# A change to a kernel

A Trainium2 kernel in raw Bass. Each change is traced through the code before it is run; then its result is given, and at the end why.

## The inputs

From the reference program:

~~~python
D_MODEL = 1024
BATCH = 1
SEQ = 1024
DEPTH = 1
N_MIXERS = 2
N_ATTN_LAYERS = (DEPTH + N_MIXERS - 1) // N_MIXERS
N_CONV_LAYERS = DEPTH // N_MIXERS
HEAD_DIM = 64
N_Q_HEADS = D_MODEL // HEAD_DIM
N_KV_HEADS = 4
GQA_GROUP = N_Q_HEADS // N_KV_HEADS
WINDOW = 128
Q_DIM = N_Q_HEADS * HEAD_DIM
KV_DIM = N_KV_HEADS * HEAD_DIM
QKV_DIM = Q_DIM + 2 * KV_DIM
NUM_BUCKETS = 32
MAX_EXACT = NUM_BUCKETS // 2
MAX_DISTANCE = 128
CONV_CHANNELS = D_MODEL
CONV_WIDTH = 31
N_EXPERTS = 32
TOP_K = 4
D_EXPERT = D_MODEL
SWIGLU_LIMIT = 7.0
SWIGLU_ALPHA = 1.702
EXPERT_BLOCK = 128
NORM_EPS = 1e-5
NEG_INF = -1e30
kernel_name = "hybrid_swa_conformer_moe_adaln"
_drawn_inputs = setup_inputs
def setup_inputs(seed: int = 0) -> dict:
    key = jax.random.key(seed)
    ks = jax.random.split(key, 32)
    D, E, F = D_MODEL, N_EXPERTS, D_EXPERT
    nrm = lambda k, shape, s: jax.random.normal(k, shape, jnp.float32) * s
    return {
        "x": nrm(ks[0], (BATCH, SEQ, D), 1.0),
        "c": nrm(ks[1], (BATCH, D), 1.0),
        "w_mod": nrm(ks[2], (DEPTH, D, 6 * D), 0.5 * D ** -0.5),
        "b_mod": nrm(ks[3], (DEPTH, 6 * D), 0.02),
        "norm_mix_g": 1.0 + nrm(ks[4], (DEPTH, D), 0.02),
        "norm_ffn_g": 1.0 + nrm(ks[5], (DEPTH, D), 0.02),
        "attn_w_qkv": nrm(ks[6], (N_ATTN_LAYERS, D, QKV_DIM), D ** -0.5),
        "attn_b_qkv": nrm(ks[7], (N_ATTN_LAYERS, QKV_DIM), 0.02),
        "attn_w_o": nrm(ks[8], (N_ATTN_LAYERS, Q_DIM, D), Q_DIM ** -0.5),
        "attn_b_o": nrm(ks[9], (N_ATTN_LAYERS, D), 0.02),
        "attn_sinks": nrm(ks[10], (N_ATTN_LAYERS, N_Q_HEADS), 0.5),
        "rel_bias_table": nrm(ks[11], (NUM_BUCKETS, N_Q_HEADS), 0.5),
        "conv_w_in": nrm(ks[12], (N_CONV_LAYERS, D, 2 * CONV_CHANNELS), D ** -0.5),
        "conv_b_in": nrm(ks[13], (N_CONV_LAYERS, 2 * CONV_CHANNELS), 0.02),
        "conv_w_dw": nrm(ks[14], (N_CONV_LAYERS, CONV_WIDTH, CONV_CHANNELS), CONV_WIDTH ** -0.5),
        "conv_b_dw": nrm(ks[15], (N_CONV_LAYERS, CONV_CHANNELS), 0.02),
        "conv_ln_g": 1.0 + nrm(ks[16], (N_CONV_LAYERS, CONV_CHANNELS), 0.02),
        "conv_ln_b": nrm(ks[17], (N_CONV_LAYERS, CONV_CHANNELS), 0.02),
        "conv_w_out": nrm(ks[18], (N_CONV_LAYERS, CONV_CHANNELS, D), CONV_CHANNELS ** -0.5),
        "conv_b_out": nrm(ks[19], (N_CONV_LAYERS, D), 0.02),
        "router_w": nrm(ks[20], (DEPTH, D, E), D ** -0.5),
        "router_b": nrm(ks[21], (DEPTH, E), 0.01),
        "moe_w_in": nrm(ks[22], (DEPTH, E, D, 2 * F), D ** -0.5),
        "moe_b_in": nrm(ks[23], (DEPTH, E, 2 * F), 0.02),
        "moe_w_out": nrm(ks[24], (DEPTH, E, F, D), F ** -0.5),
        "moe_b_out": nrm(ks[25], (DEPTH, E, D), 0.02),
        "final_norm_g": 1.0 + nrm(ks[26], (D,), 0.02),
    }
def setup_inputs(seed=0):
    import zlib
    import numpy as np
    out = dict(_drawn_inputs(seed))
    spreads = {}
    factors = {'norm_mix_g': 8.0,
     'norm_ffn_g': 3.404,
     'attn_b_qkv': 6.055,
     'attn_b_o': 5.728,
     'attn_sinks': 59.876,
     'router_b': 21.902,
     'moe_b_in': 8.0,
     'moe_b_out': 41.676,
     'final_norm_g': 7.717}
    for name, (base, spread) in spreads.items():
        noise = np.random.default_rng([zlib.crc32(name.encode()), seed]).standard_normal(out[name].shape)
        drawn = base * np.exp(spread * noise) if base else spread * noise
        out[name] = __import__('jax').numpy.asarray(drawn.astype(out[name].dtype))
    for name, factor in factors.items():
        out[name] = (out[name] * factor).astype(out[name].dtype)
    return out
~~~

## The kernel

This version passes the check below. Parts that the changes do not touch are left out, as marked.

~~~python
import numpy as np
import concourse.bass as bass
from concourse import mybir
from contextlib import ExitStack
P = 128
D = 1024
SEQ = 1024
KT = D // P
TT = SEQ // P
HD = 64
NQ, NKV, GRP = 16, 4, 4
QKV = 1536
NBUCKET = 32
E = 32
TOPK = 4
F = 1024
EPS = 1e-5
NEG = -1e30
UNITS = TT * NKV
RROW = 3 * P
ITEM = 256
NITEM = SEQ * TOPK // ITEM + E
WIDTHS = (128, 136, 144, 160, 176, 192, 224, 256)
NARROW = sum(w <= P for w in WIDTHS)
PIECE = 4096
NPIECE = 6
FIELDS = 5
NYG = 4
MCOLS = 512
NMOD = 6 * D // MCOLS
V_BMOD, V_GMIX, V_GFFN, V_BQKV, V_BO, V_N = 0, 48, 56, 64, 76, 84
def by_width(eng, width, body, first=0, end=None):
    end = len(WIDTHS) if end is None else end
    if end - first == 1:
        body(first)
        return
    mid = (first + end) // 2
    with eng.If(width < mid):
        by_width(eng, width, body, first, mid)
    with eng.Else():
        by_width(eng, width, body, mid, end)
def program(nc, x, c, w_mod, vecs, w_qkv, w_o, sinks, rel_table, router_w, router_b,
# ... lines 43 to 46 left out
    ALU = mybir.AluOpType
    ACT = mybir.ActivationFunctionType
    AX = mybir.AxisListType
    ctx = ExitStack()
    with ctx:
        def sb(name, shape, dt=f32):
            return ctx.enter_context(nc.sbuf_tensor(name, shape, dt))
        def sem(name):
            return ctx.enter_context(nc.semaphore(name))
        bias_rows_d = nc.dram_tensor("bias_rows_d", [NQ, P, RROW], f32).ap()
        xn_d = nc.dram_tensor("xn_d", [SEQ, D], f32).ap()
        list_d = nc.dram_tensor("list_d", [E * SEQ, 1], u32).ap()
        items_d = nc.dram_tensor("items_d", [NITEM + 1, FIELDS], i32).ap()
        y_d = nc.dram_tensor("y_d", [SEQ * TOPK + ITEM, D], f32).ap()
        ring = sb("ring", [P, NPIECE * PIECE])
        xr = sb("xr", [P, TT, D])
        U = sb("U", [P, 18432])
        def piece(p):
            return ring[:, p * PIECE:(p + 1) * PIECE]
# ... lines 66 to 96 left out
        xg = U[:, 4096:6144].rearrange("p (b n) -> p b n", b=2)
        xT = U[:, 6144:8192].rearrange("p (k n) -> p k n", k=KT)
        actT = U[:, 0:2048].rearrange("p (k n) -> p k n", k=KT)
        yT = U[:, 2048:4096].rearrange("p (k n) -> p k n", k=KT)
# ... lines 101 to 127 left out
        vecT = sb("vecT", [P, V_N])
        modT = sb("modT", [P, 48])
        cT = sb("cT", [P, KT])
        cS = sb("cS", [P, KT])
        cA = sb("cA", [P, KT])
        Am = sb("Am", [P, KT])
        Af = sb("Af", [P, KT])
        gbo = sb("gbo", [P, KT])
        bq8 = sb("bq8", [P, KT])
# ... lines 137 to 168 left out
        ps = ctx.enter_context(nc.psum_tensor("ps", [P, 8 * 512], f32))
        def bank(b, n=1):
            return ps[:, 512 * b:512 * (b + n)]
# ... lines 172 to 200 left out
        s_wl = [sem(f"piece_loaded{p}") for p in range(NPIECE)]
        s_idx = sem("ids_loaded"); s_g = sem("rows_gathered"); s_xtp = sem("rows_transposed"); s_xT = sem("xT_ready")
        s_mm = sem("step_product"); s_je = sem("up_evacuated"); s_gr = sem("glu_ready"); s_sg = sem("sigmoid_ready")
        s_act = sem("act_ready"); s_me = sem("down_evacuated"); s_ytp = sem("y_transposed"); s_ye = sem("y_evacuated")
        s_yst = sem("y_stored"); s_go = sem("gather_goes"); s_pego = sem("second_block_goes"); s_clear = sem("y_buffer_cleared")
        s_yd = sem("y_places_ready"); s_yg = [sem(f"y_gathered{b}") for b in range(NYG)]
# ... lines 207 to 212 left out
        def wait_group_evacuated(eng, n):
            if groups[n][0] == "v":
                eng.wait_ge(s_qv, by_dve.index(n) + 1)
            else:
                eng.wait_ge(s_qa, by_act.index(n) + 1)
        def o_start(t):
            return max(2 * KT + 2 * t, 4 * (t + 1) + 1)
# ... lines 220 to 227 left out
        STEPS = o_start(TT - 1) + 10
        def head_at(place):
            return 2 * (place % 2) + place // 2
        w_in_v = moe_w_in.rearrange("e (k p) (s q n) -> e q p k s n", p=P, s=2, n=256)
        w_out_v = moe_w_out.rearrange("e (k p) (q n) -> e q p k n", p=P, n=512)
        def load_pieces_of(eng, e, p):
            if p < 4:
                dst = piece(p).rearrange("p (k s n) -> p k s n", k=KT, s=2)
                for s in range(2):
                    last = eng.dma_start(dst[:, :, s, :], w_in_v[e, p, :, :, s, :] if isinstance(e, int)
                                         else w_in_v[bass.ds(e, 1), p, :, :, s, :].rearrange("o p k n -> (o p) k n"))
                    last.then_inc(s_wl[p], 16)
            else:
                dst = piece(p).rearrange("p (k n) -> p k n", k=KT)
                src = w_out_v[e, p - 4] if isinstance(e, int) else \
                    w_out_v[bass.ds(e, 1), p - 4].rearrange("o p k n -> (o p) k n")
                eng.dma_start(dst, src).then_inc(s_wl[p], 16)
        def y_parts(wide):
            return [(1, 0, 1), (1, 1, 1), (0, 0, 1), (0, 1, 1)] if wide else [(0, 0, 3), (0, 1, 1)]
        steps_to = [2, 4, 6, 8, 12, 16]
        block = ctx.enter_context(nc.Block())
# ... lines 249 to 253 left out
            def load_mod(n):
                earlier = [m for m in range(n) if stage_of[m] == stage_of[n]]
                if earlier:
                    sp.wait_ge(s_msum, earlier[-1] + 1)
                sp.dma_start(stages[stage_of[n]].rearrange("p (t n) -> p t n", t=KT), mod_v[n])\
                    .then_inc(s_mod[stage_of[n]], 16)
            def load_x(t):
                sp.dma_start(xr[:, t, :], x[t * P:(t + 1) * P, :]).then_inc(s_x[t], 16)
# ... lines 262 to 298 left out
            def store_normed(t):
                sp.wait_ge(s_xn2, t + 1)
                sp.dma_start(xn_d[t * P:(t + 1) * P, :], xn2[:, t % 2, :]).then_inc(s_xnd[t % 2], 16)
# ... lines 302 to 334 left out
        def _(pool):
            pc = [0]
            def link(ins):
                pc[0] += 1
                ins.then_inc(s_p, 1)
                pool.wait_ge(s_p, pc[0])
# ... lines 341 to 352 left out
            def rstd_of(first, n):
                link(pool.tensor_scalar(var[:, first:first + n], ss[:, first:first + n], 1.0 / D, EPS, ALU.mult, ALU.add))
                return pool.tensor_tensor(out=rstd[:, first:first + n], in0=var[:, first:first + n],
                                          in1=mhalf[:, 0:n], op=ALU.pow)
# ... lines 357 to 381 left out
            def load_ids(start):
                with nc.allow_non_contiguous_dma(reason="one id per partition"):
                    src = list_d[bass.ds(start, ITEM), :].rearrange("(b p) o -> p (b o)", p=P)
                    pool.dma_start(idx, src).then_inc(s_idx, 16)
            def gather_rows():
                for b in range(2):
                    pool.indirect_dma_start(out=xg[:, b, :], out_offset=None, in_=xn_d,
                                            in_offset=bass.IndirectOffsetOnAxis(ap=idx[:, b:b + 1], axis=0))\
                        .then_inc(s_g, 16)
            pool.wait_ge(s_clear, 1)
            pool.dma_start(y_d[0:1, 0:P], ysb[0:1, 0, 0:P]).then_inc(s_yst, 16)
# ... lines 393 to 397 left out
            with pool.Fori(0, NITEM) as i:
                with pool.If(i < n_items):
                    start = pool.value_load(items[:, bass.ds(i * FIELDS + FIELDS + 1, 1)], min_val=0, max_val=E * SEQ - ITEM)
                    width = pool.value_load(items[:, bass.ds(i * FIELDS + 2, 1)], min_val=0, max_val=len(WIDTHS) - 1)
                    pool.wait_ge(s_g, (i + 1) * 32)
                    load_ids(start)
                    pool.wait_ge(s_idx, (i + 2) * 16)
                    pool.wait_ge(s_xtp, (i + 1) * 4)
                    pool.sem_inc(s_go, 1)
                    gather_rows()
                    first = pool.value_load(items[:, bass.ds(i * FIELDS + 4, 1)], min_val=0, max_val=SEQ * TOPK)
                    row = y_d[bass.ds(first, ITEM), :].rearrange("(b p) n -> p b n", p=P)
                    with pool.If(width < NARROW):
                        pool.wait_ge(s_ye, i * 5 + 9)
                        pool.dma_start(row[:, 0, :], ysb[:, 0, :]).then_inc(s_yst, 16)
                    with pool.If(width >= NARROW):
                        pool.wait_ge(s_ye, i * 5 + 9)
                        pool.dma_start(row, ysb[:, :, :]).then_inc(s_yst, 16)
            pool.wait_ge(s_yst, (n_items + 1) * 16)
            pool.sem_inc(s_go, 1)
            pool.wait_ge(s_yd, 1)
            def gather_outputs(t):
                if t >= NYG:
                    pool.wait_ge(s_acc, t - NYG + 1)
                    pool.sem_inc(s_go, 1)
                for j in range(TOPK):
                    n = t * TOPK + j
                    pool.indirect_dma_start(out=yg[:, t % NYG, j, :], out_offset=None, in_=y_d[0:SEQ * TOPK, :],
                                            in_offset=bass.IndirectOffsetOnAxis(ap=ydest[:, n:n + 1], axis=0))\
                        .then_inc(s_yg[t % NYG], 16)
# ... lines 428 to 435 left out
        def _(act):
            ac = [0]
            def link(ins):
                ac[0] += 1
                ins.then_inc(s_a, 1)
                act.wait_ge(s_a, ac[0])
# ... lines 442 to 453 left out
            for t in range(TT + 1):
# ... lines 455 to 459 left out
                if t >= 1:
                    act.wait_ge(s_rstd, t)
                    act.activation(xn1[:, t - 1, :], xr[:, t - 1, :], ACT.Copy, scale=rstd[:, t - 1:t]).then_inc(s_xn, 1)
            act.wait_ge(s_coef, 1)
            for t in range(TT):
                act.wait_ge(s_xt, 2 * t + 1)
                for k in range(4):
                    last = act.activation(hT[:, k, t * P:(t + 1) * P], bank(2 * t % 4)[:, k * P:(k + 1) * P],
                                          ACT.Identity, scale=Am[:, k:k + 1], bias=modT[:, k:k + 1])
                last.then_inc(s_hta, 1)
            for n in by_act:
                kind, m, h = groups[n]
                act.wait_ge(s_qkv, n + 1)
                if kind == "k":
                    for z in range(2):
                        part = slice(64 * z, 64 * z + 64)
                        last = act.activation(kT[part, 2 * m + z, h * 512:h * 512 + 512], bank(n % 4)[part, :], ACT.Identity,
                                              bias=vecT[part, V_BQKV + 8 + m:V_BQKV + 9 + m])
                else:
                    if m == 0:
                        act.wait_ge(s_msum, NMOD)
                    last = act.activation(qT[:, 0, m, :], bank(n % 4), ACT.Identity, scale=0.125, bias=bq8[:, m:m + 1])
                last.then_inc(s_qa, 1)
            def probs_evacuate(u):
                act.wait_ge(s_ptr, u + 1)
                if u >= 2:
                    act.wait_ge(s_pv, u - 1)
                src = bank(4).rearrange("p (h k n) -> p h k n", h=2, k=2)
                dst = probsT[:, u % 2, 0:512].rearrange("p (h k n) -> p h k n", h=2, k=2)
                lo_k = 0 if u // NKV else 1
                act.activation(dst[:, :, lo_k:, :], src[:, :, lo_k:, :], ACT.Copy).then_inc(s_pta, 1)
            def heads_evacuate(u):
                b, g = u // NKV, u % NKV
                act.wait_ge(s_ot, u + 1)
                act.activation(attnT[:, 2 * g:2 * g + 2, b * P:(b + 1) * P],
                               bank(6)[:, 0:256].rearrange("p (m n) -> p m n", m=2), ACT.Copy).then_inc(s_at, 1)
            def exps(u):
                z = 0 if u // NKV else P
                act.wait_ge(s_nm, u + 1)
                for r in range(GRP):
                    act.activation(scores[:, u % 2, r, z:], scores[:, u % 2, r, z:], ACT.Exp,
                                   bias=negm[:, u % 2, r:r + 1], accum_out=rs[:, u % 2, r:r + 1])
                act.activation(es[:, u % 2, :], dsk[:, u % 2, :], ACT.Exp).then_inc(s_exp, 1)
            def squares2(t):
                act.wait_ge(s_x1, 2 * t + 2)
                if t:
                    act.wait_ge(s_sq2, t)
                act.activation(junk2, xr[:, t, :], ACT.Square, accum_out=ss[:, TT + t:TT + t + 1]).then_inc(s_sq2, 1)
            def h2_evacuate(t, h):
                act.wait_ge(s_x2, 2 * t + h + 1)
                if t >= 2 and h == 0:
                    act.wait_ge(s_lg, t - 1)
                for k in range(4 * h, 4 * h + 4):
                    last = act.activation(h2T[:, t % 2, k, :], bank(2)[:, (k % 4) * P:(k % 4 + 1) * P], ACT.Identity,
                                          scale=Af[:, k:k + 1], bias=modT[:, 24 + k:25 + k])
                last.then_inc(s_h2a, 1)
            exps(0)
            for u in range(STEPS):
                if 1 <= u <= UNITS:
                    probs_evacuate(u - 1)
                if u + 1 < UNITS:
                    exps(u + 1)
                if u - 1 in q_late:
                    m, z = q_late[u - 1]
                    act.wait_ge(s_qkv, len(groups) + u)
                    act.activation(qT[:, 1, m, z * 256:z * 256 + 256], bank(7)[:, 0:256], ACT.Identity, scale=0.125,
                                   bias=bq8[:, m:m + 1])\
                        .then_inc(s_qa, 1)
                if 2 <= u <= UNITS + 1:
                    heads_evacuate(u - 2)
                if u in normed:
                    squares2(normed[u])
                if u - 1 in x2_half:
                    h2_evacuate(*x2_half[u - 1])
            act.wait_ge(s_lv, 1)
            act.activation(gates[:, :, :], gates[:, :, :], ACT.Exp).then_inc(s_ge, 1)
            act.wait_ge(s_lg, TT)
            act.activation(yT[:, 7, 0:P], ident[:, :], ACT.Copy)
            act.activation(yT[:, 7, P:], ident[:, :], ACT.Copy).then_inc(s_me, 8)
            act.wait_ge(s_row, 16)
            n_items = act.value_load(nrow, min_val=1, max_val=NITEM)
            def item(i, n):
                for k in range(KT):
                    if k % 2 == 0:
                        act.wait_ge(s_xtp, i * 4 + k // 2 + 1)
                    act.activation(xT[:, k, 0:n], bank(4 + k // 2 % 2)[:, (k % 2) * 256:(k % 2) * 256 + n], ACT.Identity,
                                   scale=Af[:, k:k + 1], bias=modT[:, 24 + k:25 + k]).then_inc(s_xT, 1)
                for j in range(8):
                    act.wait_ge(s_gr, i * 8 + j + 1)
                    act.activation(sbuf_[:, j % 2, 0:n], gbuf[:, j % 2, 0:n], ACT.Sigmoid, scale=1.702)\
                        .then_inc(s_sg, 1)
                for m in range(8):
                    act.wait_ge(s_mm, i * 16 + 8 + m + 1)
                    act.activation(yT[:, m, 0:n], bank(m % 4)[:, 0:n], ACT.Identity, scale=modT[:, 40 + m:41 + m],
                                   bias=bias_now[:, 16 + m:17 + m]).then_inc(s_me, 1)
            with act.Fori(0, NITEM) as i:
                with act.If(i < n_items):
                    width = act.value_load(items[:, bass.ds(i * FIELDS + 2, 1)], min_val=0, max_val=len(WIDTHS) - 1)
                    by_width(act, width, lambda w: item(i, WIDTHS[w]))
            for t in range(TT):
                act.wait_ge(s_acc, t + 1)
                if t:
                    act.wait_ge(s_sq3, t)
                act.activation(junk3, xr[:, t, :], ACT.Square, accum_out=ss[:, 16 + t:17 + t]).then_inc(s_sq3, 1)
        @block.vector
        def _(dve):
            vc = [0]
            def link(ins):
                vc[0] += 1
                ins.then_inc(s_v, 1)
                dve.wait_ge(s_v, vc[0])
            dve.wait_ge(s_cs, 1)
            dve.tensor_tensor(out=cA[:, :], in0=cT[:, :], in1=cS[:, :], op=ALU.mult).then_inc(s_ca, 1)
            dve.wait_ge(s_ca, 1)
            dve.wait_ge(s_const, 1)
            dve.tensor_copy(p_f[:, :], p_i[:, :])
            link(dve.tensor_copy(e_f[:, :], e_i[:, :]))
            dve.tensor_scalar(e1k[:, :], e_f[:, :], float(SEQ), None, ALU.mult)
            dve.wait_ge(s_small, 112)
            dve.tensor_scalar(nsink[:, :].rearrange("p (g a r) -> p g a r", g=NKV, a=2),
                              sinkB[:, :].rearrange("p (g r a) -> p g a r", g=NKV, a=2), -1.0, None, ALU.mult)
            dve.wait_ge(s_vecT, 1)
            dve.tensor_scalar(bq8[:, :], vecT[:, V_BQKV:V_BQKV + 8], 0.125, None, ALU.mult)
            def mod_evacuate(n):
                dve.wait_ge(s_modmm, n + 1)
                dve.tensor_tensor(out=modT[:, 4 * n:4 * n + 4], in0=bank(6 + n % 2)[:, 4 * n:4 * n + 4],
                                  in1=vecT[:, 4 * n:4 * n + 4], op=ALU.add).then_inc(s_modT, 1)
                dve.wait_ge(s_modT, n + 1)
            def mod_sum_of(n):
                b = stage_of[n]
                dve.wait_ge(s_mod[b], 16 * (stage_of[:n].count(b) + 1))
                if n >= 2:
                    dve.wait_ge(s_modmm, n - 1)
                w = stages[b].rearrange("p (t n) -> p t n", t=KT)
                link(dve.tensor_scalar(mod_sum[:, n % 2, :], w[:, 0, :], cA[:, 0:1], None, ALU.mult))
                for t in range(1, KT):
                    ins = dve.scalar_tensor_tensor(out=mod_sum[:, n % 2, :], in0=w[:, t, :], scalar=cA[:, t:t + 1],
                                                   in1=mod_sum[:, n % 2, :], op0=ALU.mult, op1=ALU.add)
                    if t < KT - 1:
                        link(ins)
                    else:
                        ins.then_inc(s_msum, 1)
            for n in range(4):
                mod_sum_of(n)
                if n:
                    mod_evacuate(n - 1)
            mod_evacuate(3)
            link(dve.scalar_tensor_tensor(out=Am[:, :], in0=modT[:, 8:16], scalar=1.0,
                                          in1=vecT[:, V_GMIX:V_GMIX + 8], op0=ALU.add, op1=ALU.mult))
            dve.engine_nop().then_inc(s_coef, 1)
            for t in range(TT):
                dve.wait_ge(s_xt, 2 * t + 2)
                for k in range(4, 8):
                    last = dve.tensor_scalar(hT[:, k, t * P:(t + 1) * P], bank((2 * t + 1) % 4)[:, (k - 4) * P:(k - 3) * P],
                                             Am[:, k:k + 1], modT[:, k:k + 1], ALU.mult, ALU.add)
                last.then_inc(s_htv, 1)
            dve.wait_ge(s_R, 1)
            dve.tensor_tensor(out=rowsR, in0=bank(5)[0:NQ, 0:RROW], in1=fillR, op=ALU.add).then_inc(s_Rs, 1)
            mod_sum_of(4)
            mod_sum_of(5)
            for n, (kind, t, _) in enumerate(groups):
                if kind == "v":
                    dve.wait_ge(s_qkv, n + 1)
                    dve.tensor_tensor(out=vv[:, t, :], in0=bank(n % 4)[:, 0:256], in1=bvB[:, :], op=ALU.add)\
                        .then_inc(s_qv, 1)
                for piece_n in mod_after.get(n, ()):
                    mod_evacuate(piece_n)
                    if piece_n + 2 < NMOD:
                        mod_sum_of(piece_n + 2)
            dve.scalar_tensor_tensor(out=Af[:, :], in0=modT[:, 32:40], scalar=1.0,
                                     in1=vecT[:, V_GFFN:V_GFFN + 8], op0=ALU.add, op1=ALU.mult)
            link(dve.tensor_tensor(out=gbo[:, :], in0=modT[:, 16:24], in1=vecT[:, V_BO:V_BO + 8], op=ALU.mult))
            for n in range(2 * KT):
                k = n % KT
                col = modT[:, 16 + k:17 + k] if n < KT else gbo[:, k:k + 1]
                if n >= 2:
                    dve.wait_ge(s_bc, n - 1)
# ... lines 637 to 641 left out
            def scores_in(u):
                b, g = u // NKV, u % NKV
                z = 0 if b else P
                dve.wait_ge(s_sc, u + 1)
                if u >= 2:
# ... lines 647 to 656 left out
            def probs_out(u):
                lo_k = 0 if u // NKV else 1
                dve.wait_ge(s_ptr, u + 1)
                if u >= 2:
                    dve.wait_ge(s_pv, u - 1)
                src = bank(5).rearrange("p (h k n) -> p h k n", h=2, k=2)
                dst = probsT[:, u % 2, 512:1024].rearrange("p (h k n) -> p h k n", h=2, k=2)
                dve.tensor_copy(dst[:, :, lo_k:, :], src[:, :, lo_k:, :]).then_inc(s_ptv, 1)
                link(dve.tensor_tensor(out=den[:, u % 2, :], in0=rs[:, u % 2, :], in1=es[:, u % 2, :], op=ALU.add))
                dve.reciprocal(rec[:, u % 2, :], den[:, u % 2, :]).then_inc(s_rec, 1)
            def heads_out(u):
                dve.wait_ge(s_rec, u + 1)
                dve.wait_ge(s_pv, u + 1)
                if u >= 2:
                    dve.wait_ge(s_ot, u - 1)
                src = bank(6)[:, 0:256].rearrange("p (a r d) -> p a r d", a=2, r=2)
                dst = heads[:, u % 2, :].rearrange("p (r a d) -> p a r d", a=2, r=2)
                by = rec[:, u % 2, :].rearrange("p (a r o) -> p a r o", a=2, o=1).to_broadcast([P, 2, 2, HD])
                dve.tensor_tensor(out=dst, in0=src, in1=by, op=ALU.mult).then_inc(s_o, 1)
            def residual(t, h):
                cols = slice(h * 512, h * 512 + 512)
                dve.wait_ge(s_op, 2 * t + h + 1)
                dve.tensor_tensor(out=gated, in0=bank(7), in1=gmB[:, cols], op=ALU.mult).then_inc(s_gt, 1)
                dve.wait_ge(s_gt, 2 * t + h + 1)
                dve.wait_ge(s_xb, t + 1)
                dve.tensor_tensor(out=xr[:, t, cols], in0=xr[:, t, cols], in1=gated, op=ALU.add).then_inc(s_x1, 1)
            def norm2(t):
                dve.wait_ge(s_rstd2, t + 1)
                if t >= 2:
                    dve.wait_ge(s_x2, 2 * (t - 1))
                    dve.wait_ge(s_xnd[t % 2], 16 * (t // 2))
                dve.tensor_scalar(xn2[:, t % 2, :], xr[:, t, :], rstd[:, TT + t:TT + t + 1], None, ALU.mult)\
                    .then_inc(s_xn2, 1)
            def choose(t):
# ... lines 691 to 702 left out
                if t:
                    link(dve.tensor_tensor(out=macc[:, t, :], in0=macc[:, t - 1, :], in1=mask[:, t, :], op=ALU.add))
                else:
                    link(dve.tensor_copy(macc[:, 0, :], mask[:, 0, :]))
            def places(t):
                dve.wait_ge(s_rank, t + 1)
                link(dve.tensor_tensor(out=pos[:, :], in0=bank(3)[:, 0:E], in1=e1k[:, :], op=ALU.add))
                link(dve.tensor_tensor(out=ohp[:, :, :], in0=onehot[:, t, :, :],
                                       in1=pos[:, :].rearrange("p (o e) -> p o e", o=1).to_broadcast([P, TOPK, E]),
                                       op=ALU.mult))
                link(dve.tensor_reduce(out=destf[:, t * TOPK:(t + 1) * TOPK], in_=ohp[:, :, :], axis=AX.X, op=ALU.add))
                dve.tensor_copy(dest[:, t * TOPK:(t + 1) * TOPK], destf[:, t * TOPK:(t + 1) * TOPK]).then_inc(s_dest, 1)
# ... lines 715 to 733 left out
            link(dve.tensor_scalar(nb, cnt, 0.0, None, ALU.is_gt))
            for over in range(ITEM, SEQ, ITEM):
                link(dve.scalar_tensor_tensor(out=nb, in0=cnt, scalar=float(over), in1=nb, op0=ALU.is_gt, op1=ALU.add))
            link(dve.tensor_scalar(nb[:, 0:1], nb[:, 0:1], 1.0, None, ALU.max))
# ... lines 738 to 751 left out
            link(dve.scalar_tensor_tensor(out=mine, in0=ends, scalar=p_f[:, 0:1], in1=le, op0=ALU.is_gt, op1=ALU.mult))
            dve.scalar_tensor_tensor(out=lo[:, 12, :], in0=rel, scalar=float(ITEM), in1=e1k[:, :], op0=ALU.mult, op1=ALU.add)
            dve.scalar_tensor_tensor(out=lo[:, 13, :], in0=rel, scalar=float(ITEM), in1=ystarts, op0=ALU.mult, op1=ALU.add)
            link(dve.scalar_tensor_tensor(out=lo[:, 14, :], in0=rel, scalar=-float(ITEM), in1=cnt, op0=ALU.mult, op1=ALU.add))
            for col, src in ((0, e_f[:, :]), (1, lo[:, 12, :]), (4, lo[:, 13, :]), (2, lo[:, 14, :])):
                link(dve.scalar_tensor_tensor(out=junk, in0=mine, scalar=1.0, in1=src, op0=ALU.mult, op1=ALU.mult,
# ... lines 758 to 780 left out
            link(dve.tensor_tensor(out=biasT[:, :, 16:24], in0=bsrc[:, :, 16:24],
                                   in1=modT[:, 40:48].rearrange("p (o n) -> p o n", o=1).to_broadcast([P, E, 8]), op=ALU.mult))
            dve.engine_nop().then_inc(s_bT, 1)
            dve.wait_ge(s_ge, 1)
            link(dve.tensor_reduce(out=gsum, in_=gates[:, :, :], axis=AX.X, op=ALU.add))
            link(dve.reciprocal(gsum, gsum))
            link(dve.tensor_tensor(out=gates[:, :, :], in0=gates[:, :, :],
                                   in1=gsum.rearrange("p (t o) -> p t o", o=1).to_broadcast([P, TT, TOPK]), op=ALU.mult))
            dve.engine_nop().then_inc(s_ye, 3)
            dve.wait_ge(s_row, 16)
            n_items = dve.value_load(nrow, min_val=1, max_val=NITEM)
            before = vc[0]
            def last_tile_out(i):
                dve.wait_ge(s_ytp, i * 5 + 1)
                dve.tensor_copy(ysb[:, 1, 7 * P:], bank(7)[:, 0:P])
                dve.tensor_copy(ysb[:, 0, 7 * P:], bank(7)[:, 3 * P:4 * P]).then_inc(s_ye, 1)
            def item(i, e, n, wide):
                k = [0]
                per_item = 1 + 8
                def link_i(ins):
                    k[0] += 1
                    ins.then_inc(s_v, 1)
                    dve.wait_ge(s_v, i * per_item + (before + k[0]))
                last_tile_out(i)
                link_i(dve.tensor_copy(bias_now, biasT[:, bass.ds(e, 1), :].rearrange("p o n -> p (o n)")))
                def up(j):
                    dve.wait_ge(s_mm, i * 16 + j + 1)
                    dve.tensor_scalar(gbuf[:, j % 2, 0:n], bank(j % 4)[:, 0:n], bias_now[:, j:j + 1], 7.0,
                                      ALU.add, ALU.min).then_inc(s_gr, 1)
                    dve.tensor_scalar(lbuf[j % 3][:, 0:n], bank(j % 4)[:, 256:256 + n], bias_now[:, 8 + j:9 + j], -6.0,
                                      ALU.add, ALU.max).then_inc(s_je, 1)
                def activate(j):
                    dve.wait_ge(s_sg, i * 8 + j + 1)
                    link_i(dve.tensor_tensor(out=gsbuf[:, j % 2, 0:n], in0=gbuf[:, j % 2, 0:n],
                                             in1=sbuf_[:, j % 2, 0:n], op=ALU.mult))
                    dve.scalar_tensor_tensor(out=actT[:, j, 0:n], in0=lbuf[j % 3][:, 0:n], scalar=8.0,
                                             in1=gsbuf[:, j % 2, 0:n], op0=ALU.min, op1=ALU.mult).then_inc(s_act, 1)
                for j in range(9):
                    if j < 8:
                        up(j)
                    if j >= 1:
                        activate(j - 1)
                dve.wait_ge(s_yst, i * 16 + 16)
                so_far = 1
                for b, h, done in y_parts(wide):
                    rows = n - P if b else P
                    cols = 512 - h * P
                    so_far += done
                    dve.wait_ge(s_ytp, i * 5 + so_far)
                    dve.tensor_copy(ysb[0:rows, b, h * 512:h * 512 + cols], bank((4 if b else 6) + h)[0:rows, 0:cols])\
                        .then_inc(s_ye, done)
            with dve.Fori(0, NITEM) as i:
                with dve.If(i < n_items):
# ... lines 834 to 841 left out
            def link_last(ins):
                dc[0] += 1
                ins.then_inc(s_done, 1)
                dve.wait_ge(s_done, dc[0])
            def finish(t):
                dve.wait_ge(s_rstd3, t + 1)
                if t >= 2:
                    dve.wait_ge(s_st[t % 2], 16 * (t // 2))
                dve.scalar_tensor_tensor(out=outb[:, t % 2, :], in0=xr[:, t, :], scalar=rstd[:, 16 + t:17 + t],
                                         in1=fgB, op0=ALU.mult, op1=ALU.mult).then_inc(s_ob, 1)
            for t in range(TT + 1):
                if t < TT:
                    dve.wait_ge(s_yg[t % NYG], 64 * (t // NYG + 1))
                    for j in range(TOPK):
                        ins = dve.scalar_tensor_tensor(out=xr[:, t, :], in0=yg[:, t % NYG, j, :], scalar=gates[:, t, j:j + 1],
                                                       in1=xr[:, t, :], op0=ALU.mult, op1=ALU.add)
                        if j < TOPK - 1:
                            link_last(ins)
                        else:
                            ins.then_inc(s_acc, 1)
                if t >= 1:
                    finish(t - 1)
        @block.tensor
        def _(pe):
# ... lines 866 to 868 left out
            def mod_products(n):
                if n == 0:
                    pe.wait_ge(s_vecT, 1)
                elif n >= 2:
                    pe.wait_ge(s_modT, n - 1)
                pe.wait_ge(s_msum, n + 1)
                for q in range(4):
                    last = pe.matmul(bank(6 + n % 2)[:, 4 * n + q:4 * n + q + 1],
                                     mod_sum[:, n % 2, q * P:(q + 1) * P], ones[:, 0:1], start=True, stop=True)
                last.then_inc(s_modmm, 1)
# ... lines 879 to 882 left out
            for t in range(TT):
                pe.wait_ge(s_xn, t + 1)
                for h in range(2):
                    n = 2 * t + h
                    if n >= 4:
                        pe.wait_ge(s_htv if h else s_hta, (n - 4) // 2 + 1)
                    for k in range(4):
                        last = pe.transpose(bank(n % 4)[:, k * P:(k + 1) * P],
# ... lines 891 to 895 left out
            for n, (kind, m, h) in enumerate(groups):
# ... lines 897 to 900 left out
                for k in range(KT):
                    if kind == "v":
                        last = pe.matmul(bank(n % 4)[:, 0:256], hT[:, k, m * P:(m + 1) * P], wkv[:, k, 256:512],
                                         start=(k == 0), stop=(k == KT - 1))
                    else:
                        w = wq if kind == "q" else wkv
                        last = pe.matmul(bank(n % 4), w[:, k, m * P:(m + 1) * P], hT[:, k, h * 512:h * 512 + 512],
                                         start=(k == 0), stop=(k == KT - 1))
# ... lines 909 to 916 left out
            def scores_product(u):
                b, g = u // NKV, u % NKV
                if u >= 1:
                    pe.wait_ge(s_sadd, u)
                for place in range(GRP):
                    r = head_at(place)
                    part = slice(64 * (r % 2), 64 * (r % 2) + 64)
                    lo_c, lo_k = (0, (b - 1) * P) if b else (P, 0)
                    last = pe.matmul(bank(0, 2)[:, place * 256 + lo_c:place * 256 + 256],
                                     qT[part, b // 4, 2 * g + r // 2, b % 4 * P:(b % 4 + 1) * P], kT[part, g, lo_k:(b + 1) * P],
                                     start=True, stop=True)
                last.then_inc(s_sc, 1)
            def probs_transpose(u):
                pe.wait_ge(s_exp, u + 1)
                if u >= 1:
                    pe.wait_ge(s_pta, u)
                    pe.wait_ge(s_ptv, u)
                for place in range(GRP):
                    for kb in range(0 if u // NKV else 1, 2):
                        last = pe.transpose(bank(4, 2)[:, (place * 2 + kb) * P:(place * 2 + kb + 1) * P],
                                            scores[:, u % 2, place, kb * P:(kb + 1) * P], ident[:, :])
                last.then_inc(s_ptr, 1)
            def pv_product(u):
# ... lines 940 to 944 left out
                for place in range(GRP):
                    first = 0 if b else 1
                    for kb in range(first, 2):
                        last = pe.matmul(bank(6)[:, place * HD:(place + 1) * HD],
# ... lines 949 to 951 left out
            def heads_transpose(u):
                pe.wait_ge(s_o, u + 1)
                for z in range(2):
                    last = pe.transpose(bank(6)[:, z * P:(z + 1) * P], heads[:, u % 2, z * P:(z + 1) * P], ident[:, :])
                last.then_inc(s_ot, 1)
            pe.wait_ge(s_qa, len(by_act))
            pe.wait_ge(s_qv, len(by_dve))
            pe.wait_ge(s_kd, NKV * 16)
            pe.wait_ge(s_gB, 1)
            scores_product(0)
            scores_product(1)
            def o_product(t, h):
                if t == 0:
                    pe.wait_ge(s_wo[h], 16)
                pe.wait_ge(s_at, 4 * t + 4)
                if t or h:
                    pe.wait_ge(s_x1, 2 * t + h)
                else:
                    pe.wait_ge(s_qa, len(by_act) + 2 * KT)
                for k in range(KT):
                    last = pe.matmul(bank(7), attnT[:, k, t * P:(t + 1) * P], wo[:, k, h * 512:h * 512 + 512],
                                     start=(k == 0), stop=(k == KT - 1))
                last.then_inc(s_op, 1)
            def q_product(m, z):
                pe.wait_ge(s_qa, len(by_act) + 2 * m + z)
                for k in range(KT):
                    last = pe.matmul(bank(7)[:, 0:256], wq[:, k, m * P:(m + 1) * P], hT[:, k, 512 + z * 256:768 + z * 256],
                                     start=(k == 0), stop=(k == KT - 1))
                last.then_inc(s_qkv, 1)
            def xn2_transpose(t, h):
                pe.wait_ge(s_xn2, t + 1)
                if t or h:
                    pe.wait_ge(s_h2a, 2 * t + h)
                for k in range(4):
                    last = pe.transpose(bank(2)[:, k * P:(k + 1) * P],
                                        xn2[:, t % 2, (4 * h + k) * P:(4 * h + k + 1) * P], ident[:, :])
                last.then_inc(s_x2, 1)
            def logits(t):
                pe.wait_ge(s_h2a, 2 * t + 2)
                if t >= 1:
                    pe.wait_ge(s_dest, t)
                for k in range(KT):
                    last = pe.matmul(bank(3)[:, 0:E], h2T[:, t % 2, k, :], wr[:, k, :], start=(k == 0), stop=(k == KT - 1))
                last.then_inc(s_lg, 1)
            def ranks(t):
                pe.wait_ge(s_mask, t + 1)
                last = pe.matmul(bank(3)[:, 0:E], tri[:, :], mask[:, t, :], start=True, stop=(t == 0))
                if t:
                    last = pe.matmul(bank(3)[:, 0:E], ones[:, :], macc[:, t - 1, :], start=False, stop=True)
                last.then_inc(s_rank, 1)
            for u in range(STEPS):
                if u < UNITS:
                    probs_transpose(u)
                if 1 <= u <= UNITS:
                    pv_product(u - 1)
                if u + 2 < UNITS:
                    scores_product(u + 2)
                if u in q_late:
                    q_product(*q_late[u])
                if u in o_half:
                    o_product(*o_half[u])
                if u in x2_half:
                    xn2_transpose(*x2_half[u])
                if u in logit_at:
                    logits(logit_at[u])
                if u in rank_at:
                    ranks(rank_at[u])
                if 1 <= u <= UNITS:
                    heads_transpose(u - 1)
            pe.wait_ge(s_dest, TT)
            pe.matmul(bank(3)[:, 64:64 + E], ones[:, :], macc[:, TT - 1, :], start=True, stop=True).then_inc(s_cnt, 1)
            pe.wait_ge(s_brow, 16)
            for r in range(6):
                last = pe.transpose(bank(0, 2)[:, r * P:(r + 1) * P], brow[:, r, :], ident[:, :])
            last.then_inc(s_bt, 1)
            def rows_transpose(i, n, kp):
                if kp == 0:
                    pe.wait_ge(s_g, i * 32 + 32)
                    pe.wait_ge(s_ye, i * 5 + 1)
                elif kp >= 2:
                    pe.wait_ge(s_xT, i * 8 + 2 * (kp - 1))
                for k in range(2):
                    for b in range(2 if n > P else 1):
                        rows = min(n - b * P, P)
                        at = k * 256 + b * P
                        last = pe.transpose(bank(4 + kp % 2)[:, at:at + rows],
                                            xg[0:rows, b, (2 * kp + k) * P:(2 * kp + k + 1) * P], ident[0:rows, 0:rows])
                last.then_inc(s_xtp, 1)
            def last_tile_transpose(i):
                pe.wait_ge(s_me, i * 8 + 8)
                pe.wait_ge(s_ye, i * 5 + 3)
                pe.transpose(bank(7)[:, 0:P], yT[:, 7, P:2 * P], ident[:, :])
                pe.transpose(bank(7)[:, 3 * P:4 * P], yT[:, 7, 0:P], ident[:, :]).then_inc(s_ytp, 1)
            pe.wait_ge(s_bT, 1)
            pe.wait_ge(s_row, 16)
            n_items = pe.value_load(nrow, min_val=1, max_val=NITEM)
            def item(i, n, wide):
                rows_transpose(i, n, 0)
                rows_transpose(i, n, 1)
                last_tile_transpose(i)
                pe.wait_ge(s_wl[0], i * 32 + 32)
                def up_product(j, s, k):
                    w = piece(j // 2).rearrange("p (k s n) -> p k s n", k=KT, s=2)
                    return pe.matmul(bank(j % 4)[:, s * 256:s * 256 + n], w[:, k, s, (j % 2) * P:(j % 2 + 1) * P],
                                     xT[:, k, 0:n], start=(k == 0), stop=(k == KT - 1))
                for k in range(KT):
                    if k in (2, 4):
                        rows_transpose(i, n, k // 2 + 1)
                    pe.wait_ge(s_xT, i * 8 + k + 1)
                    for j in range(4):
                        if k == 0 and j == 2:
                            pe.wait_ge(s_wl[1], i * 32 + 32)
                        up_product(j, 0, k)
                for j in range(8):
                    if j >= 4:
                        if j % 2 == 0:
                            pe.wait_ge(s_wl[j // 2], i * 32 + 32)
                        pe.wait_ge(s_je, i * 8 + j - 3)
                        for k in range(KT):
                            up_product(j, 0, k)
                    for k in range(KT):
                        last = up_product(j, 1, k)
                    last.then_inc(s_mm, 1)
                for m in range(8):
                    if m % 4 == 0:
                        pe.wait_ge(s_wl[4 + m // 4], i * 16 + 16)
                    if m < 4:
                        pe.wait_ge(s_je, i * 8 + m + 5)
                    else:
                        pe.wait_ge(s_me, i * 8 + m + 5)
                    w = piece(4 + m // 4).rearrange("p (k n) -> p k n", k=KT)
                    for k in range(KT):
                        if m == 0:
                            pe.wait_ge(s_act, i * 8 + k + 1)
                        last = pe.matmul(bank(m % 4)[:, 0:n], w[:, k, (m % 4) * P:(m % 4 + 1) * P], actT[:, k, 0:n],
                                         start=(k == 0), stop=(k == KT - 1))
                    last.then_inc(s_mm, 1)
                pe.wait_ge(s_me, i * 8 + 15)
                if wide:
                    pe.sem_inc(s_pego, 1)
                for b, h, done in y_parts(wide):
                    rows = n - P if b else P
                    for m in range(4 * h, 4 + 3 * h):
                        last = pe.transpose(bank((4 if b else 6) + h)[0:rows, (m % 4) * P:(m % 4 + 1) * P],
                                            yT[:, m, b * P:b * P + rows], ident[:, :])
                    last.then_inc(s_ytp, done)
            with pe.Fori(0, NITEM) as i:
                with pe.If(i < n_items):
                    width = pe.value_load(items[:, bass.ds(i * FIELDS + 2, 1)], min_val=0, max_val=len(WIDTHS) - 1)
                    by_width(pe, width, lambda w: item(i, WIDTHS[w], w >= NARROW))
                    with pe.If(i >= n_items - 1):
                        last_tile_transpose(i + 1)
def relative_constants():
    r = np.arange(RROW)
    dist = 2 * P - 1 - r
    n = np.maximum(dist, 0)
    exact = NBUCKET // 2
    large = exact + (np.log(np.maximum(n, 1) / exact) / np.log(P / exact) * (NBUCKET - exact) + 1e-9).astype(np.int64)
    bucket = np.where(n < exact, n, np.minimum(large, NBUCKET - 1))
    inside = (dist >= 0) & (dist < P)
    rows = ((bucket[None, :] == np.arange(NBUCKET)[:, None]) & inside[None, :]).astype(np.float32)
    fill = np.where(inside, np.float32(0), np.float32(NEG)).astype(np.float32)
    return rows, np.broadcast_to(fill, (NQ, RROW)).copy()
def kernel(x, c, w_mod, b_mod, norm_mix_g, norm_ffn_g, attn_w_qkv, attn_b_qkv, attn_w_o, attn_b_o,
           attn_sinks, rel_bias_table, conv_w_in, conv_b_in, conv_w_dw, conv_b_dw, conv_ln_g, conv_ln_b,
           conv_w_out, conv_b_out, router_w, router_b, moe_w_in, moe_b_in, moe_w_out, moe_b_out,
           final_norm_g):
    import concourse.bacc as _bacc
    from concourse.bass_utils import run_bass_kernel_spmd as _run
    def rows(*vectors):
        return np.concatenate([np.asarray(v).reshape(-1, P) for v in vectors], axis=0)
    bucket_rows, window_fill = relative_constants()
    ins = {
        "x": np.asarray(x)[0], "c": np.asarray(c), "w_mod": np.asarray(w_mod)[0],
        "vecs": rows(b_mod, norm_mix_g, norm_ffn_g, attn_b_qkv, attn_b_o),
        "w_qkv": np.asarray(attn_w_qkv)[0], "w_o": np.asarray(attn_w_o)[0],
        "sinks": np.asarray(attn_sinks)[0], "rel_table": np.asarray(rel_bias_table),
        "router_w": np.asarray(router_w)[0], "router_b": np.asarray(router_b)[0],
        "moe_w_in": np.asarray(moe_w_in)[0],
        "moe_b": np.concatenate([np.asarray(moe_b_in)[0].reshape(E, 16, P), np.asarray(moe_b_out)[0].reshape(E, 8, P)],
                                axis=1).reshape(E * 24, P),
        "moe_w_out": np.asarray(moe_w_out)[0], "final_g": np.asarray(final_norm_g),
        "bucket_rows": bucket_rows, "window_fill": window_fill,
    }
    nc = _bacc.Bacc("TRN2", target_bir_lowering=False, num_devices=1)
    arrays, args = {}, []
    for name, a in ins.items():
        a = np.ascontiguousarray(a)
        arrays[f"in_{name}"] = a
        args.append(nc.dram_tensor(f"in_{name}", a.shape, mybir.dt.from_np(a.dtype), kind="ExternalInput").ap())
    args.append(nc.dram_tensor("out_0", (SEQ, D), mybir.dt.float32, kind="ExternalOutput").ap())
    program(nc, *args)
    r = _run(nc, [arrays], core_ids=[0])
    return r.results[0]["out_0"].reshape(1, SEQ, D)
~~~

## The check

Each version is built for the chip and then run in the instruction-level simulator with its race detector on. The run must end, and the outputs must be finite and agree with the reference within bounds. A version can fail by a data race, a semaphore race, a deadlock, NaN or inf, wrong values, a read of memory that it has not written, or a refusal by the build. The simulator fills memory that was never written with NaN and refuses most reads of bytes that still belong to an earlier tile.

## Change 1, to the kernel above

~~~diff
--- before.py
+++ after.py
@@ -533,17 +533,20 @@
                     h2_evacuate(*x2_half[u - 1])
             act.wait_ge(s_lv, 1)
             act.activation(gates[:, :, :], gates[:, :, :], ACT.Exp).then_inc(s_ge, 1)
+            def rows_evacuate(n, ks, done):
+                for k in ks:
+                    if k % 2 == 0:
+                        act.wait_ge(s_xtp, done + (k - ks[0]) // 2 + 1)
+                    act.activation(xT[:, k, 0:n], bank(4 + k // 2 % 2)[:, (k % 2) * 256:(k % 2) * 256 + n], ACT.Identity,
+                                   scale=Af[:, k:k + 1], bias=modT[:, 24 + k:25 + k]).then_inc(s_xT, 1)
             act.wait_ge(s_lg, TT)
             act.activation(yT[:, 7, 0:P], ident[:, :], ACT.Copy)
             act.activation(yT[:, 7, P:], ident[:, :], ACT.Copy).then_inc(s_me, 8)
+            rows_evacuate(ITEM, range(4), 0)
             act.wait_ge(s_row, 16)
             n_items = act.value_load(nrow, min_val=1, max_val=NITEM)
             def item(i, n):
-                for k in range(KT):
-                    if k % 2 == 0:
-                        act.wait_ge(s_xtp, i * 4 + k // 2 + 1)
-                    act.activation(xT[:, k, 0:n], bank(4 + k // 2 % 2)[:, (k % 2) * 256:(k % 2) * 256 + n], ACT.Identity,
-                                   scale=Af[:, k:k + 1], bias=modT[:, 24 + k:25 + k]).then_inc(s_xT, 1)
+                rows_evacuate(n, range(4, 8), i * 4 + 2)
                 for j in range(8):
                     act.wait_ge(s_gr, i * 8 + j + 1)
                     act.activation(sbuf_[:, j % 2, 0:n], gbuf[:, j % 2, 0:n], ACT.Sigmoid, scale=1.702)\
@@ -552,6 +555,8 @@
                     act.wait_ge(s_mm, i * 16 + 8 + m + 1)
                     act.activation(yT[:, m, 0:n], bank(m % 4)[:, 0:n], ACT.Identity, scale=modT[:, 40 + m:41 + m],
                                    bias=bias_now[:, 16 + m:17 + m]).then_inc(s_me, 1)
+                    if m == 4:
+                        rows_evacuate(ITEM, range(4), i * 4 + 4)
             with act.Fori(0, NITEM) as i:
                 with act.If(i < n_items):
                     width = act.value_load(items[:, bass.ds(i * FIELDS + 2, 1)], min_val=0, max_val=len(WIDTHS) - 1)
@@ -1024,12 +1029,7 @@
             for r in range(6):
                 last = pe.transpose(bank(0, 2)[:, r * P:(r + 1) * P], brow[:, r, :], ident[:, :])
             last.then_inc(s_bt, 1)
-            def rows_transpose(i, n, kp):
-                if kp == 0:
-                    pe.wait_ge(s_g, i * 32 + 32)
-                    pe.wait_ge(s_ye, i * 5 + 1)
-                elif kp >= 2:
-                    pe.wait_ge(s_xT, i * 8 + 2 * (kp - 1))
+            def rows_transpose(n, kp):
                 for k in range(2):
                     for b in range(2 if n > P else 1):
                         rows = min(n - b * P, P)
@@ -1043,25 +1043,33 @@
                 pe.transpose(bank(7)[:, 0:P], yT[:, 7, P:2 * P], ident[:, :])
                 pe.transpose(bank(7)[:, 3 * P:4 * P], yT[:, 7, 0:P], ident[:, :]).then_inc(s_ytp, 1)
             pe.wait_ge(s_bT, 1)
+            pe.wait_ge(s_g, 32)
+            rows_transpose(ITEM, 0)
+            rows_transpose(ITEM, 1)
             pe.wait_ge(s_row, 16)
             n_items = pe.value_load(nrow, min_val=1, max_val=NITEM)
             def item(i, n, wide):
-                rows_transpose(i, n, 0)
-                rows_transpose(i, n, 1)
-                last_tile_transpose(i)
                 pe.wait_ge(s_wl[0], i * 32 + 32)
                 def up_product(j, s, k):
                     w = piece(j // 2).rearrange("p (k s n) -> p k s n", k=KT, s=2)
                     return pe.matmul(bank(j % 4)[:, s * 256:s * 256 + n], w[:, k, s, (j % 2) * P:(j % 2 + 1) * P],
                                      xT[:, k, 0:n], start=(k == 0), stop=(k == KT - 1))
                 for k in range(KT):
-                    if k in (2, 4):
-                        rows_transpose(i, n, k // 2 + 1)
                     pe.wait_ge(s_xT, i * 8 + k + 1)
                     for j in range(4):
                         if k == 0 and j == 2:
                             pe.wait_ge(s_wl[1], i * 32 + 32)
+                        if k == 0 and j == 3:
+                            pe.wait_ge(s_me, i * 8 + 8)
                         up_product(j, 0, k)
+                    if k in (1, 2):
+                        if k == 1:
+                            pe.wait_ge(s_ye, i * 5 + 1)
+                        else:
+                            pe.wait_ge(s_xT, i * 8 + 4)
+                        rows_transpose(n, k + 1)
+                    if k == 2:
+                        last_tile_transpose(i)
                 for j in range(8):
                     if j >= 4:
                         if j % 2 == 0:
@@ -1086,6 +1094,10 @@
                         last = pe.matmul(bank(m % 4)[:, 0:n], w[:, k, (m % 4) * P:(m % 4 + 1) * P], actT[:, k, 0:n],
                                          start=(k == 0), stop=(k == KT - 1))
                     last.then_inc(s_mm, 1)
+                    if m == 4:
+                        pe.wait_ge(s_g, i * 32 + 64)
+                        rows_transpose(ITEM, 0)
+                        rows_transpose(ITEM, 1)
                 pe.wait_ge(s_me, i * 8 + 15)
                 if wide:
                     pe.sem_inc(s_pego, 1)
~~~

### Trace

1. The hunks, in order.
- ACT, before the loop: new `rows_evacuate(n, ks, done)`, and a call `rows_evacuate(ITEM, range(4), 0)`. It reads banks 4 and 5, writes `xT[:, 0:4, 0:256]`, waits on `s_xtp`, increments `s_xT`.
- ACT `item`: the head now evacuates only k = 4..7, with `done = i*4+2`.
- ACT `item`, after m == 4: evacuates k = 0..3 of the next item at width 256, with `done = i*4+4`.
- PE `rows_transpose`: loses its waits on `s_g`, `s_ye` and `s_xT`.
- PE, before the loop: `wait_ge(s_g, 32)`, then transposes kp 0 and 1 at width 256.
- PE `item`: kp 2 moves after k == 1, kp 3 and `last_tile_transpose` after k == 2. New waits on `s_me`, `s_ye`, `s_xT`.
- PE `item`, after m == 4: `wait_ge(s_g, i*32+64)`, then kp 0 and 1 of the next item into banks 4 and 5.

2. Counts. `s_xtp` is 2 before the loop. Item i adds kp 2 (4i+3), kp 3 (4i+4) and the next item's kp 0, 1 (4i+5, 4i+6). ACT's head waits `done + (k-4)//2 + 1`, which is 4i+3 and 4i+4. Its tail waits 4i+5 and 4i+6. For i = 0 the waits are 1, 2, then 3, 4, 5, 6; for i = 10 they are 43 to 46. `s_xT` is 4 before the loop; item i brings it to 8i+8 with k = 4..7 and 8i+12 with the tail. PE's `wait_ge(s_xT, i*8+k+1)` therefore still names column group k of item i. The counts agree.

3. Can the new waits form a cycle? Pool runs `wait_ge(s_xtp, (i+1)*4)` and then `gather_rows()`. The value 4i+4 is kp 3 of item i, issued early in the item, so `s_g` reaches 32i+64 without needing PE's later work. Pool's previous trip waits `s_ye >= 5(i-1)+9 = 5i+4`, which is `last_tile_out(i)`: the count starts at 3, so item 0 gives 4 and its parts give 8. That needs `last_tile_transpose(i)`, issued after k == 2, before the `s_g` wait. On the last trip pool still gathers, so the final tail wait is met. DVE's `up(0)` waits `s_mm`, which comes after `last_tile_transpose(i)` on PE. The lines of the first gather (393 to 397) are left out. No cycle shows in the printed lines.

4. Does the gather overwrite `xg` while PE reads it? The gather for item i+1 follows `s_xtp >= 4i+4`, attached to the last transpose of kp 3. The Trainium skill, TensorE: Matmul & The Clock Gate, states that matmuls complete in program order, so kp 0..3 of item i are done. The tail's transposes read `xg` after `s_g >= 32i+64`, and the gather after that waits 4(i+1)+4. `gather_rows` fills both blocks `b`, so all 256 rows are written before the width-256 read.

5. The write of `xT[:, 0:4]` in ACT's tail against PE's up products of item i: ACT has waited `s_mm >= 16i+13` for m = 4, and that increment follows every up product on PE. `xT` is `U[6144:8192]`, apart from `actT` and `yT`. The write of k = 4..7 in item i+1 follows ACT's `s_mm >= 16i+16`. Both are closed by `s_mm`.

6. Up products into banks 0..3 at k == 0 of item i lost the `s_me >= 8i+8` wait that `last_tile_transpose` held. The previous item waited `s_me >= 8(i-1)+15 = 8i+7`, covering m = 0..6, so banks 0, 1, 2 are free. Bank 3, read for m = 7, is guarded by the new `wait_ge(s_me, i*8+8)` at j == 3.

7. kp 2 and kp 3 into banks 4 and 5. kp 2 follows `s_xT >= 8i+2` (ACT's k = 0, 1 reads of bank 4) and `s_ye >= 5i+1`. After a wide item i-1 the parts give 5i (bank 4), 5i+1 (bank 5), 5i+2, 5i+3. So 5i+1 covers DVE's reads of both banks. kp 3 follows `s_xT >= 8i+4`. The tail's kp 0, 1 follow `s_xT >= 8i+8`, waited at k = 7. These writes are ordered.

8. The y transposes of a wide item. `NARROW` is 1, so any n above 128 is wide. `y_parts(True)` begins `(1,0,1), (1,1,1)`, and PE writes `bank((4 if b else 6) + h)`: bank 4, then bank 5. Between the tail's transposes and these writes ACT reads the same banks for k = 0..3 of item i+1 and signals only `s_xT` (8i+9..8i+12). Does PE wait for those reads? The printed waits between are those of m = 5..7 (`s_me >= 8i+10..8i+12`) and `wait_ge(s_me, i*8+15)`. `s_me` starts at 8, so m gives 8i+9+m, and 8i+15 is m = 6. On ACT, m = 5 and m = 6 are issued after the four reads. The Trainium skill, PSUM — Partial Sum Buffer, states that ScalarE's queue is strict FIFO and that an increment attached to an engine instruction fires on its completion. The reads are two to five instructions ahead of m = 6 in that queue. That gives an order through a later instruction of the same engine, not a wait on `s_xT`. Completion order on ScalarE is not stated there, so this is the weakest link, but no overlap follows from the printed lines.

9. DVE's reads of banks 4 and 5 wait `s_ytp >= 5i+2, 5i+3`, after the y transposes, so they come after ACT's reads by the same chain. The next ACT reads of bank 4 wait `s_xtp >= 4(i+1)+3`, behind PE's `s_ye` wait. `sem_inc(s_pego, 1)` is unchanged.

10. `last_tile_transpose(i)` keeps `s_me >= 8i+8` and `s_ye >= 5i+3`, covering `yT[:, 7]` and bank 7. ACT's next write of `yT[:, 7]` waits `s_mm >= 16i+16`, later on PE. ACT's write of `yT[:, m]` in item i+1 follows `s_mm` past the y transposes.

11. Before the loop. PE writes banks 4 and 5 after `s_bT` and `s_g >= 32`. The removed `s_ye >= 1` for i = 0 was met by DVE's nop of 3 after the gates. Earlier readers of those banks include `probs_evacuate` and `probs_out`, long finished: `pe.wait_ge(s_dest, TT)` and the `s_h2a` waits follow them on DVE and ACT. ACT's `xT` write stands after `s_lg >= TT`, as before, and now ahead of `s_row`. It waits `s_xtp >= 1`, hence `s_bT` and the gather. The other views of `U[6144:8192]` are in lines left out. `Af` and `modT` were already read by `h2_evacuate`.

12. Extra columns. For n = 128 or 136, columns n..255 of `xT[:, 0:4]` hold transposed gathered rows, all written by PE at width 256, and matmuls read only `0:n`. Are those rows finite? They come from `xn_d` by ids in `list_d`; how entries past a count are filled is left out, including those for the trip after the last item. The same gather ran before the change, but rows past n were not read by an engine. The transpose mixes no values across columns into `0:n`, and rows of `xn_d` are all stored. After the last tail no engine waits on `s_xT`; the gathers into `yg` follow `s_yst`, which follows ACT's m = 7.

13. Weighing. Counts match, no cycle appears, and each removed wait has a replacement. The riskiest new access is ACT's read of banks 4 and 5 in the tail against the wide y transposes, closed by `pe.wait_ge(s_me, i * 8 + 15)`. The second risk is the contents of the padding rows. The forecast is a pass; if it fails, a race on bank 4 is the likeliest form.

Verdict before the run: it passes the check (chance of passing: 70 in 100).

### Result

The version passed the check.

## Why change 1 passed

A near version failed with a data race:

~~~text
PsumBankConflict: PSUM bank conflict (core 0): PE WRITE(ps) and the earlier Activation READ(ps) both use PSUM bank 5, partitions 0-31, and nothing orders them: the earlier instruction is Activation instruction #392 and engine PE is only synchronized with Activation instructions through #391.
Prior Instruction I-1369 : ACT Activation out=[dt.float32@U_set+6912:[[18432, 128], [1, 256]]] in=[dt.float32@ps_set+2816:[[4096, 128], [1, 256]], dt.float32@modT_set+27:[[48, 128], [1, 1]], dt.float32@Af_set+3:[[8, 128], [1, 1]], 0] func=ActivationFunctionType.Identity  update:S[xT_ready]++1
[cut]
~~~

From that version to this one:

~~~diff
--- before.py
+++ after.py
@@ -1066,4 +1066,6 @@
                         if k == 1:
                             pe.wait_ge(s_ye, i * 5 + 1)
+                        else:
+                            pe.wait_ge(s_xT, i * 8 + 4)
                         rows_transpose(n, k + 1)
                     if k == 2:
~~~

`rows_transpose` already filled each of the PSUM banks 4 and 5 twice per item; the change moves those writes: kp 0 and 1 are filled ahead of the item, and kp 2 and 3 overwrite the same banks inside it. `rows_transpose` lost its own waits, so each overwrite needs a wait for ACT's reads of the old contents. For kp 2 (bank 4), the loop's `pe.wait_ge(s_xT, i * 8 + k + 1)` at k == 1 gives 8i+2, which covers the reads k = 0, 1. For kp 3 (bank 5), the same wait at k == 2 gives only 8i+3, which covers k = 2 but not k = 3.

The near version failed there. The prior instruction reads `ps_set+2816`, which is 5·512 + 256, with `Af_set+3` and `modT_set+27` at width 256: the k = 3 evacuation. PE was synchronized through #391, one instruction short of #392. The PE write is not printed; between the wait for 8i+3 at k == 2 and the wait for 8i+4 at k == 3, the only PE writes into bank 5 are kp 3's transposes, the first into columns 0:128. The line `pe.wait_ge(s_xT, i * 8 + 4)` closes it.

The rule comes from the Trainium skill, PSUM — Partial Sum Buffer: two engines on one bank and quadrant collide even at different addresses, so the missing wait would matter on a chip too (not run).

The trace in hindsight. Step 7 decided it: "kp 3 follows `s_xT >= 8i+4`" is the line whose absence broke the near version, though step 13 ranked another access as riskiest. No step's count is false. Step 11's list of earlier readers of banks 4 and 5 omits DVE's read of `bank(5)` into `rowsR`, which DVE issues long before its increment of `s_bT`. The result settles, for the simulator only, step 8's doubt over ACT's tail reads of banks 4 and 5 against the wide y transposes behind `s_me >= 8i+15`, and step 12's doubt over padding rows. Steps 3 (first gather), 11 (other views of `U[6144:8192]`, DVE's loop placing `probs_out` before `places`) and 12 (fill of `list_d`) rested on left-out lines.

To carry over. When a PE write into a reused PSUM bank is moved and its helper loses its waits, check that the remaining wait value covers the last read by another engine of any column of that bank, not only the columns being written.
